# A change to a kernel

A Trainium2 kernel in raw Bass. Each change is traced through the code before it is run; then its result is given, and at the end why.

## The inputs

From the reference program:

~~~python
D_MODEL = 1024
BATCH = 1
SEQ = 1024
DEPTH = 2
A_HEADS = 4
A_HEAD_DIM = 64
A_WIDTH = A_HEADS * 2 * A_HEAD_DIM
Q_BLOCK = 128
B_WIDTH = 512
B_GROUPS = 4
B_GROUP_DIM = B_WIDTH // B_GROUPS
B_CHUNK = 128
C_HEADS = 8
C_HEAD_DIM = 64
C_WIDTH = C_HEADS * C_HEAD_DIM
C_PATTERNS = ((128, 1), (512, 4), (2048, 16))
C_BLOCK = 128
N_BRANCH = 3
BRANCH_WIDTH = 512
IN_COLS = 4 * A_WIDTH + 3 * B_WIDTH + 4 * C_WIDTH + N_BRANCH * D_MODEL
ROPE_THETA = 500000.0
ROPE_FRAC = 4
EPS = 1e-6
N_META = 16
D_MIX = 1024
FOURIER_HEADS = 4
FOURIER_HEAD_DIM = 64
D_FOURIER = FOURIER_HEADS * FOURIER_HEAD_DIM
POOL_WINDOWS = (2, 4, 8, 16)
N_POOL_GROUPS = 4
POOL_GROUP_DIM = 64
D_POOL = N_POOL_GROUPS * POOL_GROUP_DIM
MLA_HEADS = 4
QK_NOPE_DIM = 128
QK_ROPE_DIM = 64
V_HEAD_DIM = 128
D_ATTN = MLA_HEADS * V_HEAD_DIM
Q_LORA_RANK = 384
KV_LORA_RANK = 256
ROPE_THETA_2 = 10000.0
QUERY_BLOCK = 128
NORM_EPS = 1e-6
_drawn_inputs = setup_inputs
def setup_inputs(seed=0):
    out = dict(first_inputs(seed))
    for name, value in second_inputs(seed + 1).items():
        if name != "x":
            out[name + "_2"] = value
    return out
def setup_inputs(seed=0):
    import zlib
    import numpy as np
    out = dict(_drawn_inputs(seed))
    spreads = {}
    factors = {'lam_q1': 2.75,
     'lam_k1': 3.082,
     'lam_q2': 3.207,
     'subln_g': 4.276,
     'sgu_ln_g': 7.336,
     'sgu_ln_b': 8.0,
     'norm_w_2': 4.424,
     'pool_scale_2': 8.0,
     'q_norm_w_2': 8.0,
     'kv_norm_w_2': 8.0,
     'final_norm_w_2': 2.832}
    for name, (base, spread) in spreads.items():
        noise = np.random.default_rng([zlib.crc32(name.encode()), seed]).standard_normal(out[name].shape)
        drawn = base * np.exp(spread * noise) if base else spread * noise
        out[name] = __import__('jax').numpy.asarray(drawn.astype(out[name].dtype))
    for name, factor in factors.items():
        out[name] = (out[name] * factor).astype(out[name].dtype)
    return out
~~~

## The kernel

This version passes the check below. Parts that the changes do not touch are left out, as marked.

~~~python
import math
from contextlib import ExitStack
import numpy as np
import concourse.bass as bass
from concourse import mybir
F32 = mybir.dt.float32
F32R = mybir.dt.float32r
I32 = mybir.dt.int32
ALU = mybir.AluOpType
ACT = mybir.ActivationFunctionType
AX = mybir.AxisListType
P = 128
D = 1024
S = 1024
# ... lines 15 to 27 left out
SCALE1 = 0.125
SCALE2 = 192.0 ** -0.5
LAM_INIT = [0.8 - 0.6 * math.exp(-0.3 * l) for l in range(DEPTH)]
COL = {"aq": 0, "ak": 512, "av": 1024, "az": 1536, "bu": 2048, "bv": 2560, "bz": 3072,
# ... lines 32 to 39 left out
KT = [(i * 116, min(116, L2 - i * 116)) for i in range(9)]
KC = [(0, 262), (262, 260)]
LP = 640
COL2 = {"f": 0, "fg": 256, "p": 512, "pg": 768, "cq": 1024, "ckv": 1408, "kr": 1664, "ag": 1728}
# ... lines 44 to 50 stand in the diff
PASSES = ((0, 0), (0, 1), (1, 0))
ROWS = (slice(0, 64), slice(64, P))
class Memory:
    pass
# ... lines 55 to 58 left out
def memory(nc, t):
    m = Memory()
    m.nc, m.t = nc, t
    def at(name, off, shape, dt=F32):
# ... lines 63 to 76 left out
    for i in range(NR):
        m.W.append((at(f"Whi{i}", o, [P, 1024], F32R), at(f"Wlo{i}", o + 4096, [P, 1024], F32R)))
# ... lines 79 to 180 left out
SHARED = {"ln_stats": "ln_out", "ln_mean": "ln_out", "ln_var": "ln_out", "edge": "pooled_z", "window": "pooled_z",
          "zeroes": "lo", "folded": "lo", "gelu_poly": "gelu", "gelu_in": "gelu", "shuffled": "rotated", "sine": "rotated",
          "cosine": "rotated", "cosine2": "rotated2", "sine2": "rotated2", "exp2a": "exp2", "total2": "inverse2", "lambda": "subtracted", "o_mean": "subtracted",
# ... lines 184 to 195 left out
class Port:
# ... lines 197 to 199 left out
    def wait_ge(self, event):
        told = self.signals.known.get(event)
        if told is None:
# ... lines 203 to 218 left out
    def mark(self, *event):
        if self.newest is not None:
# ... lines 221 to 224 left out
def chunk(make, key, tiles, **more):
    box = {}
    return [Unit(kind="proj", make=make, key=key, box=box, i=i, t0=t0, n=n, ends=i == len(tiles) - 1, **more)
            for i, (t0, n) in enumerate(tiles)]
class Order:
    def __init__(self):
        self.units, self.weights, self.upto = [], [], []
        self.bank, self.banks, self.bank_free = 0, WIDE, [None] * 6
        self.pt_free = self.po_free = None
        self.norms, self.spread_last = 0, {}
        self.phases, self.ph = 0, []
        self.fillers = []
        self.first_block()
        self.second_block()
        loaded = 0
        for u, upto in self.upto:
            last = min(upto, len(self.weights) - 1)
            u["loads"] = range(loaded, last + 1)
            loaded = max(loaded, last + 1)
    def put(self, kind, **more):
        return self.add(Unit(kind=kind, **more))
    def add(self, u):
        u["id"] = len(self.units)
        self.units.append(u)
        if "ph" not in u:
            u["ph"] = self.ph
        if u.opens:
            u.box["c"] = self.weight(u, u.key, u.ahead)
        if u.box is not None:
            u["c"] = u.box["c"]
        if u.banked:
            u["bank"], u["free"] = self.take()
        if u.sets:
            u.sets(u)
        if u.emptied:
            self.bank_free[u.bank] = (u.emptied, u.id)
        if u.and_then:
            self.add(u.and_then)
        return u
    def run(self, units):
        for u in units:
            self.add(u)
    def together(self, units, inside):
        self.run(units)
        for u in units[:-1]:
            u["later"] = True
        units[-1]["group"], units[-1]["inside"] = units, inside
    def fill(self, n=1):
        for _ in range(n):
            if self.fillers:
                self.add(self.fillers.pop(0))
    def take(self):
        b = self.banks[self.bank % len(self.banks)]
        self.bank += 1
        return b, self.bank_free[b]
    def weight(self, u, key, ahead=None):
        self.weights.append(key)
        i = len(self.weights) - 1
        self.upto.append((u, i + (NR - 1 if ahead is None else ahead)))
        return i
    def phase(self):
        self.phases += 1
        self.put("phase", p=self.phases)
        self.ph = [("at", e, self.phases) for e in COMPUTE]
        return self.ph
    def squares_begin(self):
# ... lines 291 to 299 left out
    def rstd(self, of, accs, count, chunk=None, more=(), within=False):
        tiles, per = (T1, 4) if of == "1" else (KT, 3)
        chunks = list(range(len(tiles) // per)) if chunk is None else [chunk]
# ... lines 303 to 306 left out
        for i, (t0, n) in u.tiles:
            if u.parts and u.parts[-1][0] == n:
                u.parts[-1][2] = i + 1
            else:
                u.parts.append([n, i, i + 1])
        self.po_free = ("mean", u.id, len(u.parts) - 1)
        return u
    def spread(self, u, within=False):
        out, per = [], len(u.tiles) // len(u.chunks)
        for j, c in enumerate(u.chunks):
            s = self.put("spread", of=u.of, tiles=u.tiles[j * per:j * per + per], powers=("power", u.id, len(u.parts) - 1),
                         banked=True, emptied="rs", ph=u.ph, more=u.more, within=within)
            self.spread_last[c] = ("spread", s.id)
            out.append(s)
# ... lines 321 to 327 left out
        self.put("norm", norm=of, part=[c * of.K + k for k in ks], rs=("rs", spread.id), x_ready=list(x_ready), h_free=h_free)
    def norm_ready(self, of):
        return [[low_event(of, c * of.K + k) for k in range(of.K)] for c in range(len(of.tcs))]
    def first_block(self):
        self.put("start")
        self.put("load_x", i=0)
        self.upto.append((self.put("first_weights"), 1))
        self.put("load_x", i=1)
        self.squares_begin()
        self.x_ready = [[("x_in", i, k) for k in range(8)] for i in range(2)]
        for i, (t0, n) in enumerate(TC1):
            for k in range(8):
                self.square("1", k, i, t0, n, ("x_in", i, k))
# ... lines 341 to 358 left out
            self.merge(l, 2, False, True)
            sums = self.output1(l)
        self.between(sums)
    def norm1(self, l, sums):
        of = self.norm_of("1", 8, 32 + 8 * l, [None] * 4, ())
        rs, = self.spread(sums)
        self.upto.append((self.put("first_weights"), len(self.weights) + NR - 1))
        self.norm(of, 0, range(2), rs, self.x_ready[0], self.h_free[0])
        other = self.rstd("1", [self.accs[1]], D, 1, within=True)
        self.norm(of, 0, range(2, 8), rs, self.x_ready[0], self.h_free[0])
        rs, = self.spread(other, within=True)
        self.norm(of, 1, range(8), rs, self.x_ready[1], self.h_free[1])
        self.h_ready = self.norm_ready(of)
        self.inside = {0: [other], 3: [rs]}
        self.phase()
    def in1(self, make, l, col, **more):
        return [Unit(kind="proj", make=make, key=("in1", l, col), of="H", K=8, koff=0, i=i, t0=t0, n=n, opens=i == 0,
                     ends=i == 1, ready=self.h_ready[i], by_k=True, banked=True, **more) for i, (t0, n) in enumerate(TC1)]
# ... lines 377 to 389 left out
    def aside(self):
        ops = next(self.table_steps, None)
        if ops is not None:
            self.put("table", ops=ops)
        return ops
    def mixing(self, l):
# ... lines 396 to 401 left out
        vtok = [[None] * 2 for _ in range(4)]
        utok = [[None] * 2 for _ in range(4)]
        def gelu(toks, j):
            def sets(u):
# ... lines 406 to 410 left out
                self.bt_free[u.b] = toks[j][u.i] = ("gelu", u.id)
            return sets
        def gate(j):
            def sets(u):
                u["a"] = 2 * (self.gn % 2)
                self.gn += 1
                u["a_free"], u["u_ready"] = self.bt_free[u.a], utok[j][u.i]
                self.bt_free[u.a] = utok[j][u.i] = ("gated_u", u.id)
            return sets
        def column(make, name, j, toks, emptied, ahead=None):
            box = {}
            sets = gate(j) if make == "gate_u" else gelu(toks, j)
            return self.in1(make, l, COL["b" + name] + j * P, j=j, box=box, sets=sets, emptied=emptied, ahead=ahead)
        v = [column("gelu_v", "v", j, vtok, "gelu", 2 - j if j < 3 else None) for j in range(4)]
        self.together([v[0][0], v[1][0], v[2][0]], self.inside)
        for u in [v[0][1], v[1][1], v[2][1]] + v[3]:
            self.add(u)
            self.aside()
            self.aside()
            self.aside()
        for j in range(4):
            self.fillers += column("gelu_u", "u", j, utok, "gelu")
            self.fillers += column("gate_u", "z", j, None, "gate_u")
        mixed = [None, None]
        vb_free = None
        for n in range(8):
            u = self.put("ln", l=l, n=n, c=slice(n * P, n * P + P), v_ready=[x[n // 4] for x in vtok], pt_free=self.pt_free,
# ... lines 438 to 440 left out
            for _ in range(2):
                self.fill()
# ... lines 443 to 446 left out
        self.fill(99)
# ... lines 448 to 455 left out
    def merge(self, l, n, first, final):
        ph = self.phase()
        if not first:
# ... lines 459 to 462 left out
        box = {}
        th = {}
        low = None
        for d in range(8):
            for g in (d, d + 1) if d % 2 == 0 else ():
                if g in DIRECT[n]:
                    th[g] = [None, None]
                    def sets(u, g=g):
                        u["th_free"] = th_free[g % 4]
                        th[g][u.i] = ("gate_now", u.id)
                    self.run(self.in1("gate_now", l, COL["gl"] + n * D + g * P, g=g, box={}, sets=sets,
                                      emptied="gate_now", freed=self.th_free))
            u = self.put("merge_in", l=l, n=n, d=d, ph=ph, first=first, stored=d not in DIRECT[n],
# ... lines 476 to 479 left out
            for i, (t0, w) in enumerate(TC1):
                x = self.add(Unit(kind="proj", make="merge", key=("wb", l, n, d // 2), box=box, of="Y", K=4, koff=512 * (d % 2),
                                  i=i, t0=t0, n=w, opens=d % 2 == 0 and i == 0, ends=d % 2 == 1 and i == 1, banked=True,
                                  ready=self.ytok[i], emptied="gated", d=d, ph=ph, ph2=ph2, first=first, final=final,
                                  th=th[d][i], mb_free=self.mb_stored[d % 4] if first else None, mt_free=mt_free[i],
                                  mb_in=None if first else ("mb_in", u.id), low=low))
                if not first:
# ... lines 487 to 492 left out
            else:
                y = self.put("merge_out", d=d, ready=("gated" if first else "merged", x.id))
# ... lines 495 to 500 left out
        self.ph = self.ph + [x for x in self.mb_stored if x is not None]
    def attention(self, l, br):
        diff = br == "a"
        self.tmp_free = [None] * 4
        qk = {"q": [None] * 2, "k": [None] * 2}
        vtok = [[None] * 2 for _ in range(2)]
        ztok = [None] * 2
# ... lines 508 to 514 stand in the diff
                    self.tmp_free[0] = ("rotated", u.id)
# ... lines 516 to 524 stand in the diff
            def sets(u):
                u["tmp_free"] = listed(self.tmp_free[u.i])
                copied[u.i] = ("v_copied", u.id)
            def turned(u):
                u["copied"] = copied[u.i]
                self.tmp_free[u.i] = ("v_turned", u.id)
                vtok[buf][u.i] = ("v_out", u.id)
            return (self.in1("value", l, COL[br + "v"] + j * P, box={}, sets=sets, emptied="v_copied")
                    + [Unit(kind="v_turn", i=i, buf=buf, rel=rel, banked=True, sets=turned, emptied="v_out")
                       for i in range(2)])
        def z_units(j):
            def sets(u):
                u["tmp_free"], u["j"], u["y_free"] = self.tmp_free[2], j, self.y_free
                self.tmp_free[2] = ztok[u.i] = ("silu_z", u.id)
            return self.in1("silu_z", l, COL[br + "z"] + j * P, box={}, sets=sets, emptied="silu_z")
        def gate_units(n):
            units = []
            for d in range(8):
                if d in DIRECT[n]:
                    continue
                def sets(u, d=d):
                    u["tmp_free"] = self.tmp_free[2]
                    self.tmp_free[2] = self.gate_stored[d] = ("gate_out", u.id)
                units += self.in1("gate_later", l, COL["gl"] + n * D + d * P, n2=n // 2, d=d, box={}, sets=sets,
                                  emptied="gate_later")
# ... lines 550 to 556 stand in the diff
        pt_free = [None, None]
        scored, softened, turned, valued = {}, {}, {}, {}
        of = dict(l=l, br=br, diff=diff)
        def geometry(s):
            j, qb = steps[s]
            return dict(of, s=s, j=j, qb=qb, nk=(qb + 1) * P, nb=qb + 1, col=96 + 12 * (s % 8),
                        p=[(2 * s + m) % 3 for m in range(2)], pt=[s % 2] if diff else [0, 1])
        def scores(s):
            j, qb = steps[s]
            keys = [qk["q"][qb // 4], qk["k"][0]] + ([qk["k"][1]] if qb >= 4 else [])
            u = self.put("scores", **geometry(s), free=[("masked", softened[s - 1].id, m) if s else None for m in (0, 0, 1, 1)],
                         ready=[x for y in keys for x in y] + [cleared])
            scored[s] = u
        def soft(s):
            g = geometry(s)
            u = self.put("soft", **g, scores=scored[s].id, p_free=[p_free[x] for x in g["p"]])
# ... lines 573 to 575 left out
        def turns(s):
# ... lines 577 to 580 left out
            for m in range(1 if diff else 2):
                for f in range(0, g["nb"], 4):
                    c = min(4, g["nb"] - f)
                    if f == 0 and m == 0:
                        pieces.append((m, f, c, None, self.pt_free))
                        self.pt_free = ("pt_out", u.id, m, f)
                    else:
                        b, free = self.take()
                        pieces.append((m, f, c, b, free))
# ... lines 590 to 592 left out
        def values(s):
            g = geometry(s)
            u = self.put("values", **g, turns=turned[s].id, soft=softened[s].id, v_ready=vtok[g["j"] % 2][:],
# ... lines 596 to 601 left out
        def finish(s):
            g = geometry(s)
            h = g["qb"] // 4
# ... lines 605 to 608 left out
            if g["qb"] % 4 == 3:
                self.tmp_free[3] = ("lo", u.id)
                self.ytok[h].append(("lo", u.id))
        self.banks = NARROW
        scores(0)
        scored[0]["free"] = self.bank_free[2:6]
# ... lines 615 to 647 stand in the diff
        self.mb_free = ("scores", scored[s].id, 1)
    def output1(self, l):
        ph = self.phase()
        xo = META if l == DEPTH - 1 else 0
# ... lines 652 to 654 left out
        for e in range(8):
            r = self.put("residual_in", l=l, e=e, ring=e % 2, ring_free=ring_free[e % 2],
                         stored=self.resready[e] if self.resready else None)
            box = {}
            for i, (t0, n) in enumerate(TC1):
                u = self.add(Unit(kind="proj", make="residual", key=("out1", l, e), box=box, of="H", K=8, koff=0, i=i, t0=t0, n=n,
                                  opens=i == 0, ends=i == 1, ready=self.h_ready[i], banked=True, emptied="residual",
                                  e=e, xo=xo, res_in=("res_in", r.id)))
                self.square("1", e, i, t0, n, ("residual", u.id), xo)
                self.x_ready[i].append(("residual", u.id))
                if e == 7:
                    self.h_free.append(("proj", u.id))
# ... lines 667 to 671 left out
            if l + 1 < DEPTH:
                x = self.put("residual_out", e=e, ready=("residual", u.id))
                self.restok.append(("res_out", x.id))
# ... lines 675 to 696 left out
            self.latent(l)
            self.attention2(l)
            rs = self.output2(l, l == DEPTH - 1)
    def norm2(self, l, rs):
        of = self.norm_of("2", 8, 60 + 8 * l, [None] * 4, ())
        of["x"] = "X2" if l else "X"
        self.upto.append((self.put("first_weights"), len(self.weights) + NR - 1))
        self.inside = {}
        self.norm(of, 0, range(2), rs[0], self.x_ready[0], self.h_free)
        if len(rs) < 3:
            other = self.rstd("2", [self.accs[2]], D, 2, within=True)
        self.norm(of, 0, range(2, 8), rs[0], self.x_ready[0], self.h_free)
        if len(rs) < 3:
# ... lines 710 to 715 left out
    def in2(self, make, key, of="H2", K=8, ready=None, **more):
        ready = self.h_ready if ready is None else ready
        return [Unit(kind="proj", make=make, key=key, of=of, K=K, koff=0, i=i, t0=t0, n=n, opens=i == 0, ends=i == 2,
                     ready=ready[i], by_k=True, banked=True, **more) for i, (t0, n) in enumerate(TC2)]
    def fourier_pool(self, l):
        ph = self.ph
        def key(n, j):
            return ("in2", l, COL2[n] + j * P)
        self.put("small_in", l=l)
        f = [self.in2("f_copy", key("f", i), x=i, box={}, emptied="f_copy", ahead=NR - 1 - i) for i in range(2)]
        p = [self.in2("p_copy", key("p", i), x=i, box={}, emptied="p_copy", ahead=i * (NR - 1)) for i in range(2)]
        self.together([f[0][0], f[1][0], p[0][0]], self.inside)
        for c in (1, 2):
            self.run([f[0][c], f[1][c], p[0][c]])
        f_ready = [("f_copy", f[i][2].id) for i in range(2)]
        u = self.put("gmix", l=l, po_free=self.po_free)
        g_ready = self.po_free = ("lo", u.id)
        fold = self.put("fold", l=l, f_ready=f_ready).id
        self.run(p[1])
        p_ready = [("p_copy", p[i][2].id) for i in range(2)]
# ... lines 736 to 744 left out
        ps_free, self.banks = self.bank_free[2:6], NARROW
        osb_free = [None, None]
        for kc, (k0, n) in enumerate(KC):
            for part in range(2):
                for piece in range(2):
                    u = self.put("dft", dkey=("dft", part, kc, piece), part=part, kc=kc, piece=piece, n=n, a_ready=a_ready,
                                 lts=((0, 1, 2), (3, 4))[piece], free=ps_free[2 * part:2 * part + 2])
                    u["c"] = self.weight(u, u.dkey)
            u = self.put("unfold", kc=kc, k0=k0, n=n, even=("dft", u.id - 2), odd=("dft", u.id), osb_free=osb_free,
                         a_ready=a_ready)
            ps_free = [("unfold", u.id, 0), ("unfold", u.id, 1), ("odd_out", u.id, 0), ("odd_out", u.id, 1)]
            osb_free = ps_free[0:2]
        fy_ready = osb_free
        self.bank_free[2:6], self.banks = ps_free, WIDE
# ... lines 759 to 763 left out
        def slot(u):
# ... lines 765 to 768 left out
            y2[u.i].append(("lo", u.id))
        for i in range(2):
            self.run(self.in2("gate_f", key("fg", i), x=i, box={}, sets=slot, emptied="silu2", fy_ready=fy_ready[i], ph3=ph3,
# ... lines 772 to 774 left out
        def gate_p(i, zs):
            u = self.in2("gate_p", key("pg", i), box={}, emptied="silu_p", sg_free=sg_free[:], ph3=ph3, l=l)
            self.run(u)
            for c, (t0, n) in enumerate(TC2):
                x = self.add(Unit(kind="pool_out", x=i, i=c, t0=t0, n=n, l=l, z_ready=zs, sg_ready=("silu_p", u[c].id),
                                  banked=True, sets=slot, emptied="pooled", y_free=self.y_free))
                z_free[0] = ("pmix", x.id)
                sg_free.append(("pooled", x.id))
# ... lines 783 to 787 left out
    def latent(self, l):
        def key(n, j):
            return ("in2", l, COL2[n] + j * P)
# ... lines 791 to 793 left out
        def latents(name, k, freed):
            def sets(u):
# ... lines 796 to 802 left out
            u = self.in2("latent", key(name, k), name=name, k=k, box={}, sets=sets, emptied="c_square", freed=freed)
            self.run(u)
            return ("c_copy", u[2].id)
        stored = [None, None]
        def gate(j):
            def sets(u):
# ... lines 809 to 812 left out
            return self.in2("gate_a", key("ag", j), j=j, box={}, sets=sets, emptied="silu_a")
# ... lines 814 to 840 left out
        self.run(gate(2))
        self.rope = [None, None]
        u = self.in2("rope2", ("kr2", l), name="kr", box={}, sets=self.rotate, emptied="cosine2", scale=1.0, rel=[])
        self.run(u)
        self.kr_ready = ("lo", u[2].id)
        self.run(gate(3))
# ... lines 847 to 851 left out
    def attention2(self, l):
        tok = {"qn": None, "kn": None, "qr": None}
        vtok = [None, None]
# ... lines 855 to 861 left out
        def ready(name):
            def sets(u):
                tok[name] = ("lo", u.id)
            return sets
        def rope_units(h, rel):
            def sets(u):
                self.rotate(u)
                tok["qr"] = ("lo", u.id)
            return self.in2("rope2", ("uq", l, 4 + h // 2), of="QN", K=3, ready=self.qn_ready, name="q", box={}, sets=sets,
                            emptied="cosine2", scale=-SCALE2, rel=rel)
        def q_units(h, rel):
            return self.in2("pair", ("uq", l, h), of="QN", K=3, ready=self.qn_ready, name="qn", scale=-SCALE2, box={},
                            sets=ready("qn"), emptied="lo", rel=rel)
        def kv_units(h, rel):
            return self.in2("pair", ("uk", l, h), of="KN", K=2, ready=self.kn_ready, name="kn", scale=None, box={},
                            sets=ready("kn"), emptied="lo", rel=rel)
        def v_units(h):
            box = {}
            def sets(u):
                vtok[h % 2] = ("v2_out", u.id)
            return [Unit(kind="values_in", key=("uv", l, h), h=h, j=j, box=box, opens=j == 0, ends=j == 2, banked=True, sets=sets,
                         emptied="v2_out", tiles=KT[3 * j:3 * j + 3], ready=self.kn_ready, rel=v_free[h % 2]) for j in range(3)]
        self.run(rope_units(0, []))
        self.run(q_units(0, []))
        self.run(kv_units(0, []))
        self.run(v_units(0))
        scored, softened, turned, valued = {}, {}, {}, {}
        def geometry(s):
            h, q = steps[s]
            g = q // 3
            return dict(l=l, s=s, h=h, q=q, q0=KT[q][0], nq=KT[q][1], col=96 + 4 * (s % 8), g=g, c0=348 * g,
                        w=344 if g == 2 else 348)
        def scores(s):
            u = self.put("scores2", **geometry(s), free=self.scores_free, ready=[*tok.values(), self.kr_ready])
            scored[s] = u
        def soft(s):
            u = self.put("soft2", **geometry(s), scores=scored[s].id, p_free=p_free[s % 2])
            softened[s] = u
            self.scores_free = [("exp2", u.id)]
        def turns(s):
            pieces = []
            u = self.put("turns2", **geometry(s), soft=softened[s].id, pieces=pieces, pt_free=pt_free[0])
            for f in range(0, 9, 4):
                if f == 0:
                    pieces.append((f, None, self.pt_free))
                    self.pt_free = ("pt2_out", u.id, f)
                else:
                    b, free = self.take()
                    pieces.append((f, b, free))
# ... lines 911 to 913 left out
        def finish(s):
            g = geometry(s)
            u = self.put("finish2", **g, rel=("scores2", scored[26].id) if g["h"] == 3 else None, normed=("o2_out", valued[s].id), pt_free=self.pt_free, sg_ready=sg[g["h"], g["g"]],
# ... lines 917 to 919 left out
            if g["q"] % 3 == 2:
                sg_free[0] = ("y2_out", u.id)
                yt_free[0] = ("lo", u.id)
                self.ya2.append(("lo", u.id))
# ... lines 924 to 927 left out
        scores(0)
        soft(0)
        gate(0, 0)
        for s, (h, q) in enumerate(steps):
            more = s + 1 < len(steps)
            if q == 0 and h < 3:
                self.fillers += v_units(h + 1)
            if more:
                scores(s + 1)
# ... lines 937 to 940 left out
            if q == 7 and h < 3:
                rel = [("scores2", scored[s + 1].id)]
                if h == 1:
                    self.fillers += rope_units(2, rel)
                self.fillers += q_units(h + 1, rel) + kv_units(h + 1, rel)
                self.fill(99)
            self.fill(1)
            u = self.put("values2", **geometry(s), turns=turned[s].id, v_ready=vtok[h % 2], po_free=self.po_free)
# ... lines 949 to 957 left out
        self.fill(99)
        self.bank_free[2:5], self.banks = self.scores_free * 3, WIDE
    def output2(self, l, final):
# ... lines 961 to 966 left out
        for e in range(8):
            r = self.put("residual2_in", l=l, e=e, ring=e % 2, ring_free=ring_free[e % 2], stored=self.resready[e])
            box = {}
            for i, (t0, n) in enumerate(TC2):
                u = self.add(Unit(kind="proj", make="residual2", key=("out2", l, e), box=box, of="Y2", K=8, koff=0, i=i, t0=t0, n=n,
                                  opens=i == 0, ends=i == 2, ready=ytok[i], banked=True, emptied="residual2", e=e,
                                  res_in=("res2_in", r.id)))
                self.square("2", e, i, t0, n, ("residual2", u.id))
                self.x_ready[i].append(("residual2", u.id))
                if e == 7 and i < 2:
                    sums.append(self.rstd("2", [self.accs[i]], D, i, within=True))
                if e == 7 and i == 1:
                    rs = self.spread(sums[0], within=True)
                    if final:
                        self.put("last", c=0, rs=("rs", rs[0].id), x_ready=self.x_ready[0])
# ... lines 982 to 984 left out
            if l + 1 < DEPTH:
                x = self.put("residual2_out", e=e, ready=("residual2", u.id))
                restok.append(("res2_out", x.id))
# ... lines 988 to 992 left out
        if final:
            rs = rs + self.spread(self.rstd("2", [self.accs[2]], D, 2))
            for c in (1, 2):
                self.put("last", c=c, rs=("rs", rs[c].id), x_ready=self.x_ready[c])
# ... lines 997 to 1001 left out
def tensor_program(pe, m, order):
# ... lines 1003 to 1012 left out
    def proj(u):
# ... lines 1014 to 1020 left out
        for k in range(u.K):
            if u.by_k:
                pe.wait_ge(u.ready[k])
            for v in group:
                w, ps = m.W[v.c % NR], m.pj[v.bank][:, 0:v.n]
# ... lines 1026 to 1029 left out
                if k == u.K - 1:
                    x.then_inc(*pe.tick("proj", v.id))
                    if v.ends:
# ... lines 1033 to 1079 left out
    def scores(u):
        qs = slice(u.qb * P, u.qb * P + P)
        for h in range(2):
# ... lines 1083 to 1091 left out
            x.then_inc(*pe.tick("scores", u.id, h))
    def turns(u):
        for h, f, c, b, free in u.pieces:
# ... lines 1095 to 1101 left out
            bank = m.pt if b is None else m.pj[b]
# ... lines 1103 to 1234 left out
def scalar_program(act, m, order):
# ... lines 1236 to 1241 left out
    def hi(dst, src, *which, scale=1.0):
        act.e.activation(dst, src, ACT.Copy, scale=scale).then_inc(*act.tick("hi", *which))
# ... lines 1244 to 1281 left out
    def gelu(u):
# ... lines 1283 to 1288 left out
        act.e.activation(b[:, :], b[:, :], ACT.Tanh, scale=GELU_C).then_inc(*act.tick("gelu_tanh", u.id))
    def gate_u(u):
# ... lines 1291 to 1293 left out
        act.e.activation(m.bt[u.a][:, :], m.pj[u.bank][:, 0:u.n], ACT.Tanh, scale=0.5).then_inc(*act.tick("tanh", u.id))
    def gate_now(u):
# ... lines 1296 to 1299 left out
        act.e.activation(m.TH[u.g % 4][:, u.t0:u.t0 + u.n], m.pj[u.bank][:, 0:u.n], ACT.Tanh, scale=0.5).then_inc(
            *act.tick("gate_now", u.id))
    def gate_later(u):
# ... lines 1303 to 1305 left out
        act.e.activation(m.tmp[2][:, :], m.pj[u.bank][:, 0:u.n], ACT.Tanh, scale=0.5).then_inc(*act.tick("gate_later", u.id))
    def silu_z(u):
# ... lines 1308 to 1310 left out
        act.e.activation(m.tmp[2][:, :], m.pj[u.bank][:, 0:u.n], ACT.Tanh, scale=0.5).then_inc(*act.tick("tanh", u.id))
# ... lines 1312 to 1318 left out
    def qk(u):
# ... lines 1320 to 1337 left out
    def v_turn(u):
        act.wait_ge(("v_turned", u.id))
        act.wait_ge(u.rel)
# ... lines 1341 to 1373 left out
    def values(u):
# ... lines 1375 to 1378 left out
        if u.diff:
# ... lines 1380 to 1382 left out
            act.e.activation(m.ob[:, :], po[:, 0:P], ACT.Copy, scale=st[:, col + 10:col + 11]).then_inc(*act.tick("o_out", u.id))
            return
        act.wait_ge(("inverse", u.soft))
        for h in range(2):
            act.e.activation(m.ob[:, 64 * h:64 * h + 64], po[:, 64 * h:64 * h + 64], ACT.Copy,
                             scale=st[:, col + 4 + h:col + 5 + h]).then_inc(*act.tick("o_out", u.id, h))
# ... lines 1389 to 1406 left out
    def f_copy(u):
        act.wait_ge(("proj", u.id))
        phase_met(u)
        act.e.activation(m.Fx[u.x][:, u.t0:u.t0 + u.n], m.pj[u.bank][:, 0:u.n], ACT.Copy).then_inc(*act.tick("f_copy", u.id))
    def p_copy(u):
# ... lines 1412 to 1415 left out
    def gate_f(u):
# ... lines 1417 to 1421 left out
        act.e.activation(w, m.pj[u.bank][:, 0:u.n], ACT.Tanh, scale=0.5).then_inc(*act.tick("tanh", u.id))
# ... lines 1423 to 1426 left out
    def gate_p(u):
# ... lines 1428 to 1430 left out
        act.e.activation(m.SG[:, u.t0:u.t0 + u.n], m.pj[u.bank][:, 0:u.n], ACT.Tanh, scale=0.5).then_inc(*act.tick("tanh", u.id))
# ... lines 1432 to 1439 left out
    def gate_a(u):
# ... lines 1441 to 1443 left out
        act.e.activation(m.qt[3 + u.slot][:, 0:u.n], m.pj[u.bank][:, 0:u.n], ACT.Tanh, scale=0.5).then_inc(*act.tick("tanh", u.id))
# ... lines 1445 to 1461 left out
    def pair(u):
# ... lines 1463 to 1472 left out
        if u.make in makes:
# ... lines 1474 to 1517 left out
    def values_in(u):
        ps = m.pj[u.bank]
        act.wait_ge(("v2", u.id))
        act.wait_ge(u.rel)
        phase_met(u)
        last = u.tiles[-1][1]
# ... lines 1524 to 1528 left out
    def soft2(u):
# ... lines 1530 to 1534 left out
        act.e.activation(p[0:nq, 0:696].rearrange("p (c n) -> p c n", c=2),
                         m.pS[0:nq, 0:1024].rearrange("p (c n) -> p c n", c=2)[:, :, 0:348], ACT.Exp, bias=st[0:nq, col:col + 1],
                         scale=-1.0, accum_out=st[0:nq, col + 1:col + 2]).then_inc(*act.tick("exp2a", u.id))
# ... lines 1538 to 1548 left out
    def values2_rest(u):
# ... lines 1550 to 1554 left out
        act.e.activation(m.ob2[0:nq, :], m.po[0:nq, 0:P], ACT.Copy, scale=st[0:nq, col + 2:col + 3]).then_inc(
            *act.tick("o2_out", u.of))
    def finish2(u):
        if u.q % 3 == 2:
            act.wait_ge(("y2_out", u.id))
            act.wait_ge(u.rel)
# ... lines 1561 to 1570 left out
def vector_program(dve, m, order):
# ... lines 1572 to 1580 left out
    def lo(dst, src, upper, *which, scale=None):
        if scale is None:
            TT(dst, src, upper.bitcast(F32), ALU.subtract).then_inc(*dve.tick("lo", *which))
        else:
            STT(out=dst, in0=src, scalar=scale, in1=upper.bitcast(F32), op0=ALU.mult, op1=ALU.subtract).then_inc(
# ... lines 1586 to 1699 left out
    def gelu(u):
# ... lines 1701 to 1723 left out
    def qk(u):
# ... lines 1725 to 1735 left out
        STT(out=t1[:, :], in0=ps, scalar=u.scale, in1=m.cos[:, c], op0=ALU.mult, op1=ALU.mult).then_inc(
# ... lines 1737 to 1739 left out
        dve.wait_ge(("cosine", u.id))
        dve.wait_ge(("sine", u.id))
        STT(out=t1[:, :], in0=sw[:, :], scalar=u.scale, in1=t1[:, :], op0=ALU.mult, op1=ALU.add).then_inc(
# ... lines 1743 to 1809 left out
    def clear(u):
        for x in u.ph:
            dve.wait_ge(x)
        for h in range(2):
            dve.e.memset(m.QL[h][ROWS[1 - h], :].bitcast(F32), 0.0).then_inc(*dve.tick("cleared", u.id, h))
        dve.mark("cleared", u.id)
# ... lines 1816 to 1838 left out
    def soft(u):
        col = u.col
        for h in range(2):
            dve.wait_ge(("scores", u.scores, h))
# ... lines 1843 to 1929 left out
    def rope2(u):
# ... lines 1931 to 1937 left out
        STT(out=t1[:, 0:n], in0=ps, scalar=u.scale, in1=m.cos2[:, t], op0=ALU.mult, op1=ALU.mult).then_inc(
# ... lines 1939 to 1942 left out
        STT(out=t1[:, 0:n], in0=sw[:, 0:n], scalar=u.scale, in1=t1[:, 0:n], op0=ALU.mult, op1=ALU.add).then_inc(
# ... lines 1944 to 1956 left out
    def pair(u):
# ... lines 1958 to 1973 left out
        if u.make in makes:
# ... lines 1975 to 2034 left out
    def unfold(u):
        n, k0 = u.n, u.k0
        for i in range(2):
# ... lines 2038 to 2042 left out
            TT(m.Fy[:, i, k0:k0 + nn], even[:, 0:nn], ob[:, 0:nn], ALU.add).then_inc(*dve.tick("unfolded", u.id, i))
# ... lines 2044 to 2063 left out
    def soft2(u):
        dve.wait_ge(("scores2", u.scores))
# ... lines 2066 to 2082 left out
    def finish2(u):
# ... lines 2084 to 2089 left out
        if u.q % 3 == 2:
# ... lines 2091 to 2093 left out
            dve.wait_ge(u.rel)
            lo(m.YA[1][:, u.h, t], yt[:, 0:u.w], m.YA[0][:, u.h, t], u.id, scale=0.5)
    def last(u):
# ... lines 2097 to 2111 left out
def gpsimd_program(pool, m, order):
# ... lines 2113 to 2116 left out
    def load(c):
# ... lines 2118 to 2120 left out
        pool.wait_ge(("wused", c - NR))
# ... lines 2122 to 2212 left out
def sync_program(sp, m, order):
# ... lines 2214 to 2244 left out
    def merge_in(u):
# ... lines 2246 to 2250 left out
        if u.stored:
# ... lines 2252 to 2254 left out
            START(m.TH[i][:, :], t["gates"][u.l, u.n // 2, u.d, :, :]).then_inc(*sp.landing(f"gl{i}", "th_in", u.id))
# ... lines 2256 to 2259 left out
    def proj(u):
        c = slice(u.t0, u.t0 + u.n)
        if u.make == "gate_later":
            sp.wait_ge(("gate_later", u.id))
            START(t["gates"][u.key[1], u.n2, u.d, :, c], m.tmp[2][:, :]).then_inc(*sp.landing("gs", "gate_out", u.id))
# ... lines 2265 to 2308 left out
    def last(u):
# ... lines 2310 to 2347 left out
def constants():
# ... lines 2349 to 2355 left out
    rel = q - (np.arange(S)[None, :] - 896)
# ... lines 2357 to 2395 left out
def stream(order, a):
    out = np.zeros((len(order), P, 1024), np.float32)
    dft = dft_tokens()
    for i, key in enumerate(order):
# ... lines 2400 to 2416 left out
        elif key[0] in ("uk", "uv"):
            w = a["w_ukv_2"][key[1]]
            out[i, :, 0:256] = tile_columns(w, key[2] * 256 + (P if key[0] == "uv" else 0))
        elif key[0] == "dft":
            k0, n = KC[key[2]]
# ... lines 2422 to 2470 left out
~~~

## The check

Each version is built for the chip and then run in the instruction-level simulator with its race detector on. The run must end, and the outputs must be finite and agree with the reference within bounds. A version can fail by a data race, a semaphore race, a deadlock, NaN or inf, wrong values, a read of memory that it has not written, or a refusal by the build. The simulator fills memory that was never written with NaN and refuses most reads of bytes that still belong to an earlier tile.

## Change 1, to the kernel above

~~~diff
--- before.py
+++ after.py
@@ -44,7 +44,7 @@
 def width(key):
     return {"uq": 384, "uk": 256, "uv": 256}.get(key[0], 1024) if key[0] != "dft" else KC[key[2]][1] * (3 if key[3] == 0 else 2)
 NR = 3
-SHARE = {"a": (1, 1, 1, 1), "c": (2, 2, 2, 2)}
+SHARE = {"a": (0, 0, 1, 3), "c": (1, 2, 2, 3)}
 DIRECT = {0: (1, 3, 5, 7), 1: range(8), 2: ()}
 NS = 2
 COMPUTE = ("pe", "act", "dve", "pool")
@@ -508,7 +508,7 @@
         self.ytok = [[], []]
         v_free = [None, None]
         po_x = {}
-        def qk_units(j, rel):
+        def qk_units(j, rels):
             def sets_of(name):
                 def sets(u):
                     u["sw_free"], u["t1_free"] = listed(self.tmp_free[0]), listed(self.tmp_free[1])
@@ -516,9 +516,12 @@
                     self.tmp_free[1] = [("qk_hi", u.id), ("qk_lo", u.id)]
                     qk[name][u.i] = self.tmp_free[1]
                 return sets
-            return [u for name in "qk" for u in self.in1("qk", l, COL[br + name] + j * P, name=name, box={}, rel=rel,
-                                                         scale=-SCALE1 if name == "q" else 1.0, sets=sets_of(name),
-                                                         emptied="cosine")]
+            units = [self.in1("qk", l, COL[br + name] + j * P, name=name, box={}, scale=-SCALE1 if name == "q" else 1.0,
+                              sets=sets_of(name), emptied="cosine") for name in "qk"]
+            for pair in units:
+                for u in pair:
+                    u["rel"] = rels[u.name, u.i]
+            return units
         def v_units(j):
             buf, rel = j % 2, v_free[j % 2]
             copied = {}
@@ -550,7 +553,8 @@
             return units
         self.gate_stored = {}
         cleared = ("cleared", self.put("clear").id)
-        self.run(qk_units(0, None))
+        (q0, q1), (k0, k1) = qk_units(0, {(x, i): None for x in "qk" for i in range(2)})
+        self.run([q0, q1, k0, k1])
         self.run(v_units(0))
         steps = [(j, qb) for j in range(4) for qb in range(8)]
         p_free = [None] * 3
@@ -615,33 +619,42 @@
         soft(0)
         gates = gate_units(0 if diff else 2)
         share = SHARE[br]
+        held = []
+        def plan(j):
+            others = z_units(j)
+            others[1:1] = held
+            held.clear()
+            g = gates[2 * sum(share[0:j]):2 * sum(share[0:j + 1])]
+            if j == 3:
+                others += g
+                return [others[len(others) * i // 8:len(others) * (i + 1) // 8] for i in range(8)]
+            read = [[], []]
+            (q0, q1), (k0, k1) = qk_units(j + 1, {("q", 0): read[0], ("q", 1): read[1], ("k", 0): read[1], ("k", 1): read[1]})
+            v = v_units(j + 1)
+            others += v[0:2] + g + [q0]
+            at = others.index(v[1])
+            v[1]["and_then"], others[at + 1]["and_then"] = v[2], v[3]
+            held.append(k1)
+            reads.append(read)
+            n = len(others)
+            return [others[(n * i + 5) // 6:(n * (i + 1) + 5) // 6] for i in range(6)] + [[k0], [q1]]
+        reads = []
         for s, (j, qb) in enumerate(steps):
             more = s + 1 < len(steps)
             if qb == 0:
-                z, g = z_units(j), gates[2 * sum(share[0:j]):2 * sum(share[0:j + 1])]
-                v = v_units(j + 1) if j < 3 else []
-                if v:
-                    v[1]["and_then"], g[0]["and_then"] = v[2], v[3]
-                self.fillers += z + v[0:2] + g
+                amid = plan(j)
             if more:
                 scores(s + 1)
             turns(s)
             if more:
                 soft(s + 1)
-            if qb == 6 and j < 3:
-                self.fill(len(self.fillers) % 2)
-                rel = [("scores", scored[s + 1].id, m) for m in range(2)]
-                self.fillers = qk_units(j + 1, rel) + self.fillers
-                self.fill(4)
-            if j < 3 or qb in (0, 4) or len(self.fillers) >= 8 - qb:
-                self.fill(1)
+            if j < 3 and qb in (3, 6):
+                reads[j][qb // 6] += [("scores", scored[s + qb // 6].id, h) for h in range(2)]
+            self.run(amid[qb])
             if s:
                 finish(s - 1)
             values(s)
-            if qb == 7:
-                self.fill(99)
         finish(s)
-        self.fill(99)
         self.banks = WIDE
         self.bank_free[2:6] = [("masked", softened[s].id, m) for m in (0, 0, 1, 1)]
         self.th_free = self.phase()
~~~

### Trace

1. The diff, hunk by hunk.
 - `SHARE` changes from one or two gate pairs per `j` to (0,0,1,3) for "a" and (1,2,2,3) for "c".
 - `qk_units` takes a dict `rels`, gives each unit its own `rel`, and returns two pairs. This touches the Q and K halves, `tmp_free[0]` and `tmp_free[1]`.
 - The first call passes None for all four units and runs q0, q1, k0, k1 in that order.
 - The step loop: `plan(j)` cuts z, held k1, v, gates and q0 over qb 0..5, puts k0 at qb 6 and q1 at qb 7. The v turns are chained by `and_then`. `reads` replaces the single `rel`, and both `fill(99)` calls go.

2. Gate totals. For "a", `DIRECT[0]` skips d = 1,3,5,7, so `gate_units(0)` gives 8 units. The slices are [0:0], [0:0], [0:2], [2:8], total 8. For "c", `DIRECT[2]` is empty, giving 16 units; the slices are 2, 4, 4 and 6, total 16. Every gate is placed once.

3. Slices. Branch "a", j=0: others = z0, z1, v0, v1, q0, n=5. The bounds (5i+5)//6 are 0,1,2,3,4,5,5. So qb 0..4 run z0, z1, v0, v1, q0; qb 5 is empty, qb 6 is k0, qb 7 is q1. For j=1: z0, k1, z1, v0, v1, q0, one per qb. For j=2, n=8, bounds 0,2,3,4,6,7,8, with z0 and k1 at qb 0. For j=3: z0, k1, z1 and 6 gates, n=9, bounds 9i//8, all placed by qb 7. In "c", j=1 has n=10 and again k1 lies in the first slice. Nothing is dropped, so the missing `fill(99)` leaves no remainder.

4. Are Q and K overwritten while read? `reads[j][0]` gets `scored[s]` at qb 3, the last step with `qb // 4 == 0`; q0 runs at qb 4 or 5 and carries it. `reads[j][1]` gets `scored[s + 1]` at qb 6, the qb 7 scores, and `scores(s + 1)` ran earlier in the same trip. It is appended before `self.run(amid[qb])` adds k0. q1 and k1 share that list. Both matmul halves h = 0, 1 are named. The old readers are covered.

5. Are the new Q and K ready? Scores for (j+1, 0) are put at (j, 7), before q1, and take `qk["q"][0]` and `qk["k"][0]`; q0 and k0 were added at qb 4/5 and 6. Scores for (j+1, 4) are put at qb 3 of j+1; q1 came at (j, 7) and k1 by qb 1. With `nk = (qb + 1) * P`, qb 3 reads 512 keys, one half. The tokens are current.

6. z and finish. At (j+1, 0) only z0, or z0 with k1, precedes `finish(s - 1)` for qb 7, which belongs to h = 1. `ztok[1]` still names the old z1 there. z1 arrives by qb 2, before `finish` of qb 4 at trip 5. This holds.

7. Scratch tiles `tmp[0]` and `tmp[1]`. A value unit i takes `u["tmp_free"] = listed(self.tmp_free[u.i])` and is emptied by `v_copied`; the scratch is declared free only when its turn unit is added: `self.tmp_free[u.i] = ("v_turned", u.id)`. A qk unit takes `u["sw_free"], u["t1_free"] = listed(self.tmp_free[0]), listed(self.tmp_free[1])`, and the Vector engine writes both (`out=t1[:, :]`, `sw`). So a qk unit must not be added between value 1 and turn 1.

8. Which unit stands there? `at = others.index(v[1])`; `v[1]["and_then"] = v[2]` and `others[at + 1]["and_then"] = v[3]`. In `others += v[0:2] + g + [q0]`, "a" has an empty g for j=0 and j=1. With at = 3 at j=0, `others[4]` is q0. Before the change `g[0]` stood there, a gate unit that uses `tmp[2]` (`m.tmp[2][:, :]` in `gate_later`).

9. Order inside `add(q0)`: `if u.sets: u.sets(u)` runs first, then `self.add(u.and_then)`. When q0 reads `self.tmp_free[1]`, it still holds the previous k1's `qk_hi`/`qk_lo` or the previous head's turn, whichever was added last. Neither the v1 copy nor `("v_turned", v3)` is in it. Turn 0 is registered, since v2 was added right after v1, so `sw_free` is sound; `t1_free` is not.

10. Could another wait close it? The Tensor queue holds proj(v1), turn 0, proj(q0), turn 1. The Vector engine needs proj(q0), old frees and `rel` = scores of qb 3, all earlier than turn 1 on the Tensor queue. Its cosine write of t1, `STT(out=t1[:, :], in0=ps, ...)`, may start as turn 1 reads the v copy in that scratch. The Tensor engine waits for `copied[1]`, which orders the copy before the turn but not the turn before the cosine. Nothing printed orders the turn's read against the write. The bank helps no more: q0's bank free event refers to an earlier user of that bank. The ordinals match: the bookkeeping index 1 serves both users. The assignments of `t1` (lines 1725 to 1735) and of the v copy's destination are left out, but the free lists name them.

11. In "c", share[0..2] = 1, 2, 2 gives `others[at + 1]` as a gate, so there the hole is absent. In "a", j=2 has two gate units and is also sound. The fault stands at (a, j=0, qb 4) and (a, j=1, qb 5), in both layers.

12. Weight ring. q opens as w and k as w+1; k0 at qb 6 asks for w+3, and `pool.wait_ge(("wused", c - NR))` waits for w, which ends with q1 at qb 7. The GpSimd queue stalls there for a trip. Does the Tensor engine need GpSimd work before q1? `SHARED` puts shuffled, cosine and sine with rotated, on the Vector engine's side; GpSimd's own work is in lines left out, so no hang can be shown.

13. Ranking. The t1 overwrite is met at the first "a" head, before the k0 stall. Values could also go wrong, since turn 1 may transpose cosine products, but the detector sees unordered accesses on any timing. A deadlock through the GpSimd stall is a lesser possibility. The forecast is a data race between the Vector write of `tmp[1]` for q0 and the Tensor read of it for v turn 1.

Verdict before the run: it fails with a data race (chance of passing: 6 in 100).

### Result

The version failed with a data race.

~~~text
RaceCondition: Single-core race (core 0)
WRITE(tmp1_81) without proper synchronization with prior op READ(tmp1_81) which is PE instruction #1633, but this WRITE is only synchronized with PE instructions through #1632.
Prior Instruction I-3188 :  PE Matmult wait:S[s_pt_out]>=6 out=[dt.float32@pj1_set:[[512, 128], [1, 128]]] in=[dt.float32@ident_64_set:[[128, 128], [1, 128]], dt.float32@tmp1_81_set:[[512, 128], [1, 128]]] start_tensor_calc=True stop_tensor_calc=True is_transpose=True tile_size=(128, 128) tile_position=(0, 0) 
Current Instruction I-23386 : DVE TensorScalarPtr out=[dt.float32@tmp1_81_set:[[512, 128], [1, 512]]] in=[dt.float32@pj0_set:[[512, 128], [1, 512]], -0.125, dt.float32@cos_68_set:[[1024, 128], [1, 512]]] op0=AluOpType.mult reverse0=False op1=AluOpType.mult reverse1=False apply_transpose=False is_tensor_scalar_addr=False is_scalar_tensor_tensor=True is_tensor_tensor_scan=False negate_second_output=False  update:S[s_rotated]++1
~~~

## Trying a fix

Steps 8 to 11 found this. PE #1633 is the second value turn, reading `tmp1_81`; the DVE multiply by -0.125 is q0's cosine, covered only through #1632. Turn 1 must be registered before q0: the first gate carries it, or turn 0 where `g` is empty.

~~~diff
--- before.py
+++ after.py
@@ -633,6 +633,5 @@
             v = v_units(j + 1)
             others += v[0:2] + g + [q0]
-            at = others.index(v[1])
-            v[1]["and_then"], others[at + 1]["and_then"] = v[2], v[3]
+            v[1]["and_then"], (g or v[2:])[0]["and_then"] = v[2], v[3]
             held.append(k1)
             reads.append(read)
~~~

With empty `g`, `add` now places v1, turn 0, turn 1, then q0, so q0's `t1_free` holds turn 1's `v_turned`. Where gates exist the order is unchanged. Back-to-back turns shift bank use, but each take still records its free event. The remaining risk is the GpSimd stall at k0 or z0 on a weight slot whose last use comes later, which could show as a deadlock. A pass is more likely than not. Chance of passing: 72 in 100.

The patched version passed the check.

The run confirms that registering turn 1 before q0 closes the reported race, and the stall that the forecast feared ended in no deadlock. The patched version was not run on a chip. The patch cures the fault: q0's free list now names turn 1, and the q0, k0 and q1 slots and `SHARE` stay. Given up, for branch "a" at j=0 and j=1, is the projection between the two turns.

## Why change 1 failed

The rule comes from the code's free lists: a scratch writer must be ordered after the last earlier reader, by the wait that the list gives it or by another chain of waits. The list gives that wait only if the reader is registered before the writer takes the list. Before change 1 the carrier was always a gate unit on `tmp[2]`, with at least one gate pair for every j.

A run on a chip could go wrong too: the Trainium skill's architecture overview says engines run in parallel and unsynchronized access to the same memory is a real hazard.

The trace in hindsight. The forecast was right. Steps 8 and 9 decided it, and both hold: `others[4]` is q0 at j=0, and `sets` runs before `and_then`. Recounted, q0 falls at qb 4 for j=0 and qb 5 for j=1.

The result settles step 10's doubt whether some other wait ordered the pair: none did. Step 6 leans on left-out lines of `finish`, steps 10 and 11 on the left-out value and turn bodies; the message confirms `tmp1` only.

Step 12's stall is real in the print: k0 asks for w+3, which needs w, freed by q1 at qb 7. The patched version keeps that load order and passed, so the stall ends in no deadlock in the simulator.

To carry over. When a schedule change can empty a list whose element carried a chained unit, check which unit becomes the carrier, and whether it reads the free list that the chained unit updates before that update happens.
